# A change to a kernel

A Trainium2 kernel in Tile. Each change is traced through the code before it is run; then its result is given, and at the end why.

## The inputs

From the reference program:

~~~python
D_MODEL = 1024
BATCH = 1
SEQ = 256
DEPTH = 2
DEC_BATCH = 1
DEC_SEQ = 256
PAST_LEN = 128
N_META = 16
GRID_W = 64
BLOCK = 128
PAD = BLOCK - N_META
RET_HEADS = 4
RET_QK_DIM = 128
RET_V_DIM = 256
ATT_HEADS = 8
ATT_KV_HEADS = 2
ATT_HEAD_DIM = 128
D_FF = ((8 * D_MODEL + 3 * 256 - 1) // (3 * 256)) * 256
ROPE_BASE = 10000.0
NORM_EPS = 1e-6
RET_QK_W = RET_HEADS * RET_QK_DIM
RET_V_W = RET_HEADS * RET_V_DIM
ATT_Q_W = ATT_HEADS * ATT_HEAD_DIM
ATT_KV_W = ATT_KV_HEADS * ATT_HEAD_DIM
IN_SPLITS = (RET_QK_W, RET_QK_W, RET_V_W, RET_V_W, ATT_Q_W, ATT_KV_W, ATT_KV_W, D_MODEL, D_MODEL)
IN_WIDTH = RET_QK_W * 2 + RET_V_W * 2 + ATT_Q_W + ATT_KV_W * 2 + D_MODEL * 2
kernel_name = "hybrid_retention_gqa_encoder"
_drawn_inputs = setup_inputs
def setup_inputs(seed: int = 0) -> dict:
    key = jax.random.key(seed)
    ks = jax.random.split(key, 20)
    nrm = jax.random.normal
    base_decay = 5.0 + jnp.arange(RET_HEADS, dtype=jnp.float32)
    return {
        'x_prompt': nrm(ks[0], (BATCH, SEQ, D_MODEL), jnp.float32),
        'x_sample': nrm(ks[1], (DEC_BATCH, DEC_SEQ, D_MODEL), jnp.float32),
        'meta_tokens': nrm(ks[2], (N_META, D_MODEL), jnp.float32),
        'norm_mix': 1.0 + 0.02 * nrm(ks[3], (DEPTH, D_MODEL), jnp.float32),
        'w_in': nrm(ks[4], (DEPTH, D_MODEL, IN_WIDTH), jnp.float32) * D_MODEL ** -0.5,
        'ret_decay': base_decay[None, None, :] + 0.1 * nrm(ks[5], (DEPTH, 2, RET_HEADS), jnp.float32),
        'q_norm': 1.0 + 0.02 * nrm(ks[6], (DEPTH, ATT_HEAD_DIM), jnp.float32),
        'k_norm': 1.0 + 0.02 * nrm(ks[7], (DEPTH, ATT_HEAD_DIM), jnp.float32),
        'w_ret_o': nrm(ks[8], (DEPTH, RET_V_W, D_MODEL), jnp.float32) * RET_V_W ** -0.5,
        'w_att_o': nrm(ks[9], (DEPTH, ATT_Q_W, D_MODEL), jnp.float32) * ATT_Q_W ** -0.5,
        'w_out': nrm(ks[10], (DEPTH, D_MODEL, D_MODEL), jnp.float32) * D_MODEL ** -0.5,
        'norm_ffn': 1.0 + 0.02 * nrm(ks[11], (DEPTH, D_MODEL), jnp.float32),
        'w_ffn_in': nrm(ks[12], (DEPTH, D_MODEL, 2 * D_FF), jnp.float32) * D_MODEL ** -0.5,
        'w_ffn_out': nrm(ks[13], (DEPTH, D_FF, D_MODEL), jnp.float32) * D_FF ** -0.5,
        'norm_final': 1.0 + 0.02 * nrm(ks[14], (D_MODEL,), jnp.float32),
    }
def setup_inputs(seed=0):
    import zlib
    import numpy as np
    out = dict(_drawn_inputs(seed))
    spreads = {}
    factors = {'norm_mix': 2.756, 'q_norm': 8.0, 'k_norm': 8.0, 'norm_ffn': 2.759, 'norm_final': 2.874}
    for name, (base, spread) in spreads.items():
        noise = np.random.default_rng([zlib.crc32(name.encode()), seed]).standard_normal(out[name].shape)
        drawn = base * np.exp(spread * noise) if base else spread * noise
        out[name] = __import__('jax').numpy.asarray(drawn.astype(out[name].dtype))
    for name, factor in factors.items():
        out[name] = (out[name] * factor).astype(out[name].dtype)
    return out
~~~

## The kernel

This version passes the check below.

~~~python
import math
from contextlib import ExitStack
import numpy as np
import concourse.bass as bass
import concourse.tile as tile
from concourse import mybir
from concourse.masks import make_identity
F32 = mybir.dt.float32
F16 = mybir.dt.float16
I32 = mybir.dt.int32
F32R = mybir.dt.float32r
AF = mybir.ActivationFunctionType
ALU = mybir.AluOpType
AX = mybir.AxisListType
PSUM = bass.MemoryType.PSUM
DRAM = bass.MemoryType.DRAM
P = 128
D = 1024
KT = 8
S = 256
M = 16
N = S + M
DEPTH = 2
DFF = 2816
NF = DFF // P
EPS = 1e-6
QSC = 128.0 ** -0.5
GROUPS = ((0, 8), (8, 15), (15, 22))
DW = 16 + 128 + 272
BOTH, WARM, NSOLO = 2, 14, (4, 2)
NST, NK = 3, 4
NWK = ((8, 0, 5), (4, 2, 5))
NAO = ((2, 0, 2), (2, 2, 2), (2, 0, 2), (2, 2, 0))
NW, AHEAD, NTMP, NLIN = 4, 2, ((8, 0), (4, 4)), 3
DV, DS, DT, DO, DR, DN = 1, 3, 3, 2, 2, 1
FQ = (((2, 2), (2, 2), (2, 2), (1, 2), (1, 1), (1, 1), (1, 1), (1, 0)),
      ((4,), (4,), (4,), (4,), (4,), (2,), (2,), (2,)))
W_IN = {}
for _n, _c in (("rq", 4), ("rk", 4), ("rv", 8), ("rg", 8), ("aq", 8), ("ak", 2), ("av", 2), ("gr", 8), ("ga", 8)):
    W_IN[_n] = sum(c for _, c in W_IN.values())
    W_IN[_n] = (W_IN[_n], _c)
W_IN = {k: o for k, (o, _) in W_IN.items()}
NCST = (2 * DEPTH + 1) * KT + 2 * DEPTH + DEPTH * 8
KCH = ((16, 128, 0), (144, 128, 1))
def tables():
    f = np.float32
    lin = np.arange(64, dtype=f) * (f(1) / f(63))
    lin[-1] = 1
    ret_inv = np.power(10000.0, -lin.astype(np.float64)).astype(f)
    ax_inv = (10000.0 ** (-np.arange(32, dtype=np.float64) * 2.0 / 64)).astype(f)
    pos = np.arange(N, dtype=f)
    ra = (pos[:, None] * ret_inv[None, :]).astype(f)
    zeros = np.zeros(M, f)
    rows = np.concatenate([zeros, np.repeat(np.arange(S // 64, dtype=f), 64)])
    cols = np.concatenate([zeros, np.tile(np.arange(64, dtype=f), S // 64)])
    rowa = (rows[:, None] * ax_inv[None, :]).astype(f)
    cola = (cols[:, None] * ax_inv[None, :]).astype(f)
    def cs(a):
        a = a.astype(np.float64).T
        return np.cos(a).astype(f), np.sin(a).astype(f)
    c, s = cs(ra)
    tab = [np.concatenate([c, c]), np.concatenate([s, -s])]
    cr, sr = cs(rowa)
    cc, sc = cs(cola)
    tab += [np.concatenate([cr, cr, cc, cc]), np.concatenate([-sr, sr, -sc, sc])]
    rope = np.ascontiguousarray(np.stack(tab, axis=1))
    w = np.arange(DW, dtype=f)[None, :] - f(144) - np.arange(P, dtype=f)[:, None]
    rel = np.ascontiguousarray(np.stack([np.maximum(w, 0), np.maximum(-w, 0)], axis=1))
    return rope.astype(f), rel.astype(np.float16)
def hybrid_kernel(tc, ctx, a, y_dram):
    nc = tc.nc
    V, A, T, G = nc.vector, nc.scalar, nc.tensor, nc.gpsimd
    const = ctx.enter_context(tc.tile_pool(name="const", bufs=1))
    act = ctx.enter_context(tc.tile_pool(name="act", bufs=1))
    wts = ctx.enter_context(tc.tile_pool(name="wts", bufs=1))
    rows = ctx.enter_context(tc.tile_pool(name="rows", bufs=1))
    sml = ctx.enter_context(tc.tile_pool(name="sml", bufs=24))
    psl = ctx.enter_context(tc.tile_pool(name="psl", bufs=NLIN, space=PSUM))
    pss = ctx.enter_context(tc.tile_pool(name="pss", bufs=1, space=PSUM))
    psa = ctx.enter_context(tc.tile_pool(name="psa", bufs=6 - NLIN, space=PSUM))
    dpool = ctx.enter_context(tc.tile_pool(name="dpool", bufs=1, space=DRAM))
    def f32(t):
        return t.bitcast(F32)
    def lin(name="lin"):
        return psl.tile([P, 512], F32, tag="lin", name=name)
    def att(name="att"):
        return psa.tile([P, 512], F32, tag="att", name=name)
    def tmpt(name):
        return E["tmp"].tile([P, N], F32, tag="t", name=name, bufs=E["nt"][0])
    def small(name, w=1):
        return sml.tile([P, w], F32, tag="s", name=name)
    def grid(tag, dtype, pool=act, n=KT):
        t = pool.tile([P, n, 2, N], dtype, tag=tag, name=tag)
        return [t[:, :, 0], t[:, :, 1], t[:, :, :, M:]]
    def at(g, s, j, c0):
        return g[s][:, j] if s == BOTH else g[s][:, j, c0:]
    def of(ps, s, c0):
        return ps.rearrange("p (s n) -> p s n", s=2) if s == BOTH else ps[:, c0:N]
    def scratch(name, s, c0):
        if s == BOTH:
            return E["tmp"].tile([P, 2, S], F32, tag="t2", name=name, bufs=E["nt"][1])
        return tmpt(name)[:, c0:]
    def tab(i, s, c0, q=slice(None)):
        if s == BOTH:
            t = rope[q, i, M:].unsqueeze(1)
            return t.to_broadcast([t.shape[0], 2, S])
        return rope[q, i, c0:]
    E = {"h": grid("f", F32)}
    def open_tmp(l):
        if l:
            E["ct"].close()
        E["ct"], E["nt"] = ExitStack(), NTMP[l]
        E["tmp"] = E["ct"].enter_context(tc.tile_pool(name=f"tmp{l}", bufs=1))
    open_tmp(0)
    cst = const.tile([P, NCST], F32, name="cst")
    rope = const.tile([P, 4, N], F32, name="rope")
    nc.gpsimd.dma_start(cst, a["cst"])
    ident = const.tile([P, P], F32, name="ident")
    ones = const.tile([P, P], F32, name="ones")
    V.memset(ones, 1.0)
    make_identity(nc, ident)
    lnscb = const.tile([P, 1], F32, name="lnscb")
    V.memset(lnscb, math.log(QSC))
    ng = (2 * DEPTH + 1) * KT
    gains = cst[:, :ng].rearrange("p (g k) -> p g k", k=KT)
    qkg = cst[:, ng:ng + 2 * DEPTH]
    dec = cst[:, ng + 2 * DEPTH:]
    v80s = [const.tile([80, P], F32R, name=f"v80_{i}") for i in range(5)]
    p80s = [const.tile([80, N], F32R, name=f"p80_{i}") for i in range(2)]
    pm80s = [const.tile([80, 64], F32R, name=f"pm80_{i}") for i in range(2)]
    for t in v80s + p80s + pm80s:
        G.memset(f32(t), 0.0)
    turn = {"v": 0, "p": 0, "m": 0}
    def nxt(kind, ring):
        turn[kind] += 1
        return ring[(turn[kind] - 1) % len(ring)]
    lg = const.tile([P, DEPTH * 8], F32, name="lg")
    def decays():
        A.activation(lg, dec, AF.Exp, scale=-math.log(2.0))
        V.tensor_scalar(lg, lg, -1.0, 1.0, ALU.mult, ALU.add)
        A.activation(lg, lg, AF.Ln)
    def unit_ap(key):
        l, kind, j = key
        if kind == "ao":
            return a["w_att_o"][l, j], KT
        if kind == "ro":
            return a["w_ret_o"][l, j], KT
        if kind == "wo":
            return a["w_out"][l, j], KT
        if kind == "fa":
            return a["w_ffn_in"][l, j], KT
        if kind == "fu":
            return a["w_ffn_in"][l, NF + j], KT
        if kind[:2] == "fo":
            f0, f1 = GROUPS[int(kind[2:])]
            return a["w_ffn_out"][l, j][:, f0:f1], f1 - f0
        return a["w_in"][l, W_IN[kind] + j], KT
    wq, wready = [], {}
    def prefetch(n):
        while len(wready) < min(n, len(wq)):
            key = wq[len(wready)]
            ap, kt = unit_ap(key)
            wh = wts.tile([P, KT, P], F32R, tag="wh", name="wh", bufs=NW)
            wl = wts.tile([P, KT, P], F32R, tag="wl", name="wl", bufs=NW)
            for k in range(0, kt, NK):
                n = min(NK, kt - k)
                st = wts.tile([P, NK, P], F32, tag="st", name="wst", bufs=NST)
                nc.sync.dma_start(st[:, :n], ap[:, k:k + n])
                A.copy(wh[:, k:k + n], st[:, :n])
                V.tensor_tensor(wl[:, k:k + n], st[:, :n], f32(wh)[:, k:k + n], ALU.subtract)
            wready[key] = (wh, wl, kt)
    def mm(ps, key, hi, lo, s, c0):
        prefetch(wq.index(key) + 1 + AHEAD)
        wh, wl, kt = wready[key]
        out = of(ps, s, c0)
        for k in range(kt):
            T.matmul(out, wh[:, k], at(hi, s, k, c0), start=(k == 0), stop=False)
            T.matmul(out, wh[:, k], at(lo, s, k, c0), start=False, stop=False)
            T.matmul(out, wl[:, k], at(hi, s, k, c0), start=False, stop=(k == kt - 1))
    def split(dst_hi, dst_lo, src):
        A.copy(dst_hi, src)
        V.tensor_tensor(dst_lo, src, f32(dst_hi), ALU.subtract)
    def tanh(out, ps):
        A.activation(out, ps, AF.Tanh, scale=0.5)
    def mean_eps(x, ss, n):
        V.tensor_scalar(x, ss, 1.0 / n, EPS, ALU.mult, ALU.add)
    def rsqrt(ss, n, c=1.0, rows=P):
        x = small("rx", ss.shape[1])[:rows]
        mean_eps(x, ss, n)
        return newton(x, c)
    def newton(x, c):
        rows, m = x.shape
        r, w = (small(nm, m)[:rows] for nm in ("rr", "rw"))
        f = 0.375 * c
        V.tensor_scalar(r.bitcast(I32), x.bitcast(I32), -0.5, float(0x5F3759DF), ALU.mult, ALU.add)
        V.tensor_tensor(w, r, r, ALU.mult)
        V.scalar_tensor_tensor(w, w, -0.5 * f, x, ALU.mult, ALU.mult)
        V.scalar_tensor_tensor(r, w, 1.5 * f, r, ALU.add, ALU.mult)
        V.tensor_tensor(w, r, r, ALU.mult)
        V.scalar_tensor_tensor(w, w, 1.0 / (f * f), x, ALU.mult, ALU.mult)
        V.scalar_tensor_tensor(w, w, -10.0 / 3, w, ALU.add, ALU.mult)
        V.scalar_tensor_tensor(r, w, 5.0, r, ALU.add, ALU.mult)
        return r
    def colsum(sqs, c0, n, c=1.0, out=None):
        ps = att("css")
        for j, sq in enumerate(sqs):
            T.matmul(ps[:, c0:N], ones, sq, start=(j == 0), stop=(j == len(sqs) - 1))
        r = rows.tile([P, N], F32, tag="r", name="r", bufs=2) if out is None else out
        b = rows.tile([P, S + 32], F32, tag="rb", name="rb")
        nb = 8
        V.transpose(b[:, :S], ps[:, M:N])
        if c0 == 0:
            nb = 9
            V.transpose(b[:, S:], ps[:, :32])
        y = rsqrt(b[:, :nb * 32].rearrange("p (b j) -> p b j", j=32)[:, :, 0], n, c)
        if c0 == 0:
            V.transpose(r[:, :32], y[:, 8:9].to_broadcast([P, 32]))
        V.transpose(r[:, M:], y[:, :8].unsqueeze(2).to_broadcast([P, 8, 32]))
        return r
    acc = {}
    def norm_add(s, ht, c0, j):
        sq = scratch("sq", s, c0)
        A.activation(sq, ht, AF.Square)
        if j == 0:
            if s != 1:
                acc["t"] = rows.tile([P, 2, N], F32, tag="acc", name="acc")[:, :, c0:]
            if s != BOTH:
                acc[s] = [acc["t"][:, s]]
            else:
                acc[0], acc[1], acc[BOTH] = [acc["t"][:, 0]], [acc["t"][:, 1]], [acc["t"]]
            V.tensor_copy(acc[s][0], sq)
        elif j == KT - 1:
            acc[s].append(sq)
        else:
            V.tensor_tensor(acc[s][0], acc[s][0], sq, ALU.add)
    def norm_apply(s, gi, c0):
        r = colsum(acc.pop(s), c0, D)
        for k in range(KT):
            later(k // 2 if s else 0, norm_split, s, gi, c0, r, k)
        due(slot[0])
    def norm_split(s, gi, c0, r, k):
        t = tmpt("xn")[:, c0:]
        V.scalar_tensor_tensor(t, E["h"][s][:, k, c0:], gains[:, gi, k:k + 1], r[:, c0:], ALU.mult, ALU.mult)
        split(E["xh"][s][:, k, c0:], E["xl"][s][:, k, c0:], t)
    prog, steps, slot = [], [], [0]
    def later(d, f, *args):
        steps.append((slot[0] + d, f, args))
    def due(upto):
        while True:
            i = next((i for i, x in enumerate(steps) if x[0] <= upto), None)
            if i is None:
                return
            _, f, args = steps.pop(i)
            f(*args)
    def flush(kinds):
        while True:
            i = next((i for i, x in enumerate(steps) if x[1] in kinds), None)
            if i is None:
                return
            _, f, args = steps.pop(i)
            f(*args)
    def L(key, s, post):
        prog.append((key, s, post))
    def do(f, *args):
        prog.append((None, f, args))
    def layer(l):
        first = l == 0
        q0 = 0 if first else M
        st = {}
        def m0(s, c0=0):
            return M if first and s else c0
        def open_mixer():
            E["xh"], E["xl"] = grid("xh", F32R), grid("xl", F32R)
        def open_att():
            E["nqk"], E["nqk2"], E["nv"] = NWK[l]
            if not first:
                E["c1"].close()
                open_tmp(l)
            if not first:
                E["oh"], E["ol"] = grid("oh", F32R), grid("ol", F32R)
            E["sg"] = grid("f", F32)
            E["cm"], E["c1"] = ExitStack(), ExitStack()
            mpp = E["cm"].enter_context(tc.tile_pool(name=f"mp{l}", bufs=1))
            E["mp"] = grid("mp", F32, pool=mpp)
            E["wk"] = E["c1"].enter_context(tc.tile_pool(name=f"wka{l}", bufs=1))
            E["rel"] = E["wk"].tile([P, 2, DW], F16, name="rel")
            nc.sync.dma_start(E["rel"], a["rel"])
        def qkt(name):
            return E["wk"].tile([P, 2, N], F32R, tag="qk", name=name, bufs=E["nqk"])
        def qkt2(name):
            return E["wk"].tile([P, 2, 2, S], F32R, tag="qk2", name=name, bufs=E["nqk2"])
        def rope_ret(p, s, c0):
            t, u = scratch("rt", s, c0), scratch("ru", s, c0)
            V.tensor_tensor(t, p, tab(0, s, c0), ALU.mult)
            for a0, b0 in ((0, 64), (64, 0)):
                V.tensor_tensor(u[a0:a0 + 64], p[b0:b0 + 64], tab(1, s, c0, slice(b0, b0 + 64)), ALU.mult)
            V.tensor_tensor(t, t, u, ALU.add)
            return t
        def rope_ax(p, gi, s, c0):
            t, u = scratch("at", s, c0), scratch("au", s, c0)
            for a0, b0 in ((0, 32), (32, 0), (64, 96), (96, 64)):
                A.mul(u[a0:a0 + 32], p[b0:b0 + 32], qkg[b0:b0 + 32, gi:gi + 1])
            V.scalar_tensor_tensor(t, p, qkg[:, gi:gi + 1], tab(2, s, c0), ALU.mult, ALU.mult)
            V.tensor_tensor(u, u, tab(3, s, c0), ALU.mult)
            V.tensor_tensor(t, t, u, ALU.add)
            return t
        def ret_qk(ps, kind, hr, s, c0):
            t = rope_ret(of(ps, s, c0), s, c0)
            if s == BOTH:
                q = qkt2(kind)
                split(q[:, 0], q[:, 1], t)
                for i in range(2):
                    st[kind, i] = q[:, :, i]
                    later(DR + 2 * i, ret_s, i, hr)
                return
            q = qkt(kind)
            split(q[:, 0, c0:], q[:, 1, c0:], t)
            if first:
                if s:
                    A.copy(q[:, :, :M], f32(st[kind, "meta"])[:, :, :M])
                else:
                    st[kind, "meta"] = q
            st[kind, s] = q
            if kind == "rq":
                later(DR, ret_s, s, hr)
        def val1(ps, key):
            vt = tmpt("vt")
            c0 = m0(key[2])
            A.copy(vt[:, c0:], ps[:, c0:N])
            st["vt", key] = vt
            later(DV, val2, key)
        def val2(key):
            vt = st.pop(("vt", key))
            pt = att("vps")
            for c, w, i in KCH:
                T.transpose(pt[:, i * P:(i + 1) * P], vt[:, c:c + w], ident)
            v = E["wk"].tile([P, 2, 2, P], F32R, tag="v", name="v", bufs=E["nv"])
            split(v[:, 0], v[:, 1], pt[:, :2 * P].rearrange("p (c d) -> p c d", c=2))
            if first and key[2]:
                v80 = st.pop(("v80", key[:2]))
            else:
                T.transpose(pt[:M, 2 * P:3 * P], vt[:, :M], ident)
                v80 = nxt("v", v80s)
                mp = pt[:M, 2 * P:3 * P]
                A.copy(v80[0:16], mp)
                A.copy(v80[64:80], mp)
                V.tensor_tensor(v80[32:48], mp, f32(v80)[0:16], ALU.subtract)
                st["v80", key[:2]] = v80
            st["v", key] = (v, v80)
            if key[0] == "r" and key[1] % 2:
                later(DV, ret_o1, key[2], key[1] // 2)
        def pv(ps, v, v80, pt, p80, c0, c1, o=0):
            n = 0
            for i in range(2):
                for vi, pi in ((0, 0), (0, 1), (1, 0)):
                    T.matmul(ps[:, c0:c1], v[:, vi, i], pt[:, pi, i, c0 - o:c1 - o], start=(n == 0), stop=False)
                    n += 1
            T.matmul(ps[:, c0:c1], v80, p80[:, c0:c1], start=False, stop=True)
        def qk_mm(out, lq, c, w, r, r0, r1):
            T.matmul(out, lq[:, 0, c:c + w], r[:, 0, r0:r1], start=True, stop=False)
            T.matmul(out, lq[:, 0, c:c + w], r[:, 1, r0:r1], start=False, stop=False)
            T.matmul(out, lq[:, 1, c:c + w], r[:, 0, r0:r1], start=False, stop=True)
        def att_k1(ps, g, s):
            c0 = m0(s)
            sq = tmpt("ksq")
            A.activation(sq[:, c0:], ps[:, c0:N], AF.Square)
            st["k", g, s] = (rope_ax(ps[:, c0:N], 2 * l + 1, s, c0), sq)
            later(1, att_k2, g, s)
        def att_k2(g, s):
            c0 = m0(s)
            t, sq = st["k", g, s]
            r = colsum([sq[:, c0:]], c0, P)
            V.tensor_tensor(t, t, r[:, c0:], ALU.mult)
            k = qkt("k")
            split(k[:, 0, c0:], k[:, 1, c0:], t)
            if first and s:
                A.copy(k[:, :, :M], f32(st["k", g, 0])[:, :, :M])
            st["k", g, s] = k
        def att_q1(ps, s, hq):
            g, j = divmod(hq, 4)
            sq = scratch("qsq", s, M)
            A.activation(sq, of(ps, s, M), AF.Square)
            if s == BOTH:
                p = of(ps, s, M)
                st["sq", 0], st["sq", 1] = sq[:, 0], sq[:, 1]
                t = rope_ax(p, 2 * l, s, M)
                q = qkt2("q")
                split(q[:, 0], q[:, 1], t)
                for i in range(2):
                    st["q", i, hq] = q[:, :, i]
            else:
                st["sq", s] = sq
                c0 = m0(s, q0)
                t = rope_ax(ps[:, c0:N], 2 * l, s, c0)
                q = qkt("q")
                split(q[:, 0, M:], q[:, 1, M:], t[:, M - c0:])
                if c0 == 0:
                    if j == 0:
                        E["qm", g] = E["wk"].tile([P, 2, 64], F32R, tag="qm", name="qm", bufs=2)
                        E["sqm", g] = E["wk"].tile([P, 64], F32, tag="sqm", name="sqm")
                    qm, sqm = E["qm", g], E["sqm", g]
                    A.activation(sqm[:, j * M:(j + 1) * M], ps[:, :M], AF.Square)
                    split(qm[:, 0, j * M:(j + 1) * M], qm[:, 1, j * M:(j + 1) * M], t[:, :M])
                st["q", s, hq] = q[:, :, M:]
            if s:
                later(1, att_q2, hq, (st["sq", 0], st["sq", 1]))
                for s_ in range(2):
                    later(DS + 3 * s_, att_s, s_, hq)
                    if first and j == 3:
                        later(DS + 3 * s_ + 1, meta_s, s_, g)
        def att_q2(hq, sqs):
            ss = att("qss")
            for s in range(2):
                for i in range(2):
                    o = 4 * s + 2 * i
                    T.matmul(ss[:, o:o + 1], sqs[s][:, i * P:(i + 1) * P], ones[:, :1], start=True, stop=True)
            r = rsqrt(ss[:, :8].rearrange("p (a b) -> p a b", b=2)[:, :, 0], P, QSC)
            for s in range(2):
                st["qr", s, hq] = r[:, 2 * s:2 * s + 2]
        def softmax(sc, m, rows, r):
            mx, nb, sm, rs = (small(nm, m)[:rows] for nm in ("mx", "nb", "sm", "rs"))
            V.tensor_reduce(mx, sc, AX.X, ALU.max)
            V.scalar_tensor_tensor(nb, mx, -1.0, r, ALU.mult, ALU.mult)
            ps = []
            for i in range(m):
                p = tmpt("p")
                A.activation(p[:rows], sc[:, i], AF.Exp, scale=r[:, i:i + 1], bias=nb[:, i:i + 1],
                             accum_out=sm[:, i:i + 1])
                ps.append(p)
            V.reciprocal(rs, sm)
            for i in range(m):
                V.tensor_scalar(ps[i][:rows], ps[i][:rows], rs[:, i:i + 1], None, ALU.mult)
            return ps
        def att_s(s, hq):
            q, r = st.pop(("q", s, hq)), st.pop(("qr", s, hq))
            sc = pss.tile([P, 2, 512], F32, tag="sc", name="sc")
            for i in range(2):
                qk_mm(sc[:, i, :N], q, i * P, P, st["k", hq // 4, s], 0, N)
            st["p", s, hq] = softmax(sc[:, :, :N], 2, P, r)
            later(DT, att_t, s, hq)
        def att_t(s, hq):
            ps = st.pop(("p", s, hq))
            pt = E["wk"].tile([P, 2, 2, N - q0], F32R, tag="pt", name="pt", bufs=2)
            p80 = nxt("p", p80s)
            tp = att("ptp")
            for c, w, i in KCH:
                for j in range(2):
                    o = i * S + j * P
                    T.transpose(tp[:, o:o + P], ps[j][:, c:c + w], ident)
            split(pt[:, 0, :, M - q0:], pt[:, 1, :, M - q0:], tp.rearrange("p (c q) -> p c q", c=2))
            tp = att("ptm")
            for j in range(2):
                T.transpose(tp[:M, j * P:(j + 1) * P], ps[j][:, :M], ident)
            A.copy(p80[0:16, M:], tp[:M, :S])
            A.copy(p80[32:48, M:], tp[:M, :S])
            V.tensor_tensor(p80[64:80, M:], tp[:M, :S], f32(p80)[0:16, M:], ALU.subtract)
            st["pt", s, hq] = (pt, p80)
            later(DO, att_o, s, hq)
        def att_o(s, hq):
            pt, p80 = st.pop(("pt", s, hq))
            po = att("po")
            pv(po, *st["v", ("a", hq // 4, s)], pt, p80, M, N, q0)
            split(E["oh"][s][:, hq, M:], E["ol"][s][:, hq, M:], po[:, M:N])
        def meta_s(s, g):
            if s == 0:
                ss = att("mss")
                T.matmul(ss[:64, 0:1], E["sqm", g], ones[:, :1], start=True, stop=True)
                st["mr", g] = rsqrt(ss[:64, 0:1], P, QSC, rows=64)
            r = st["mr", g]
            sc = pss.tile([P, 2, 512], F32, tag="sc", name="msc")[:64, :1, :N]
            qk_mm(sc[:, 0], E["qm", g], 0, 64, st["k", g, s], 0, N)
            st["mp", s, g] = softmax(sc, 1, 64, r)[0]
            later(DT, meta_t, s, g)
        def meta_t(s, g):
            p = st.pop(("mp", s, g))
            tp = att("mtp")
            for c, w, i in KCH:
                T.transpose(tp[:, i * 64:(i + 1) * 64], p[:64, c:c + w], ident[:64, :64])
            T.transpose(tp[:M, 128:192], p[:64, :M], ident[:64, :64])
            ptm = E["wk"].tile([P, 2, 2, 64], F32R, tag="ptm", name="ptm", bufs=1)
            split(ptm[:, 0], ptm[:, 1], tp[:, :P].rearrange("p (c d) -> p c d", c=2))
            p80 = nxt("m", pm80s)
            A.copy(p80[0:16], tp[:M, 128:192])
            A.copy(p80[32:48], tp[:M, 128:192])
            V.tensor_tensor(p80[64:80], tp[:M, 128:192], f32(p80)[0:16], ALU.subtract)
            st["mpt", s, g] = (ptm, p80)
            later(DO, meta_o, s, g)
        def meta_o(s, g):
            ptm, p80 = st.pop(("mpt", s, g))
            po = att("mpo")
            pv(po, *st["v", ("a", g, s)], ptm, p80, 0, 64)
            for j in range(4):
                split(E["oh"][s][:, 4 * g + j, :M], E["ol"][s][:, 4 * g + j, :M], po[:, j * M:(j + 1) * M])
        def fin_rg(ps, s, j):
            c0 = m0(s, q0)
            p, t, u = of(ps, s, c0), scratch("gt", s, c0), at(E["sg"], s, j, c0)
            tanh(t, p)
            V.scalar_tensor_tensor(u, t, 1.0, p, ALU.add, ALU.mult)
            if first and s and j == KT - 1:
                G.tensor_copy(E["sg"][1][:, :, :M], E["sg"][0][:, :, :M])
        def fin_ga(ps, s, j):
            c0 = m0(s, q0)
            p = of(ps, s, c0)
            if ("r", s) in st:
                t = tmpt("gs")[:, c0:]
                V.tensor_tensor(t, p, st["r", s][:, c0:], ALU.mult)
                p = t
            tanh(at(E["mp"], s, j, c0), p)
            if first and s and j == KT - 1:
                G.tensor_copy(E["mp"][1][:, :, :M], E["mp"][0][:, :, :M])
        def fin_ao(ps, s, j):
            m = at(E["mp"], s, j, q0)
            V.scalar_tensor_tensor(m, m, 1.0, of(ps, s, q0), ALU.add, ALU.mult)
        def ret_d(hr):
            rel = E["rel"]
            dm = E["wk"].tile([P, DW], F32, tag="dm", name="dm")
            V.tensor_scalar(dm, rel[:, 1], lg[:, l * 8 + 4 + hr:l * 8 + 5 + hr], None, ALU.mult)
            V.scalar_tensor_tensor(dm, rel[:, 0], lg[:, l * 8 + hr:l * 8 + 1 + hr], dm, ALU.mult, ALU.add)
            A.activation(dm, dm, AF.Exp, bias=lnscb)
            st["dm", hr] = dm
        def ret_s(s, hr):
            q, k, dm = st.pop(("rq", s)), st.pop(("rk", s)), st["dm", hr]
            pt = E["wk"].tile([P, 2, 2, N - q0], F32R, tag="pt", name="rpt", bufs=2)
            p80 = nxt("p", p80s)
            for c, w, i in KCH:
                sc = att("rsc")
                qk_mm(sc[:, q0:N], k, c, w, q, 0, N - q0)
                t = tmpt("rs")
                b0 = 144 - c
                V.tensor_tensor(t[:, q0:], sc[:, q0:N], dm[:, b0 + q0:b0 + N], ALU.mult)
                split(pt[:, 0, i], pt[:, 1, i], t[:, q0:])
            sc = att("rsm")
            qk_mm(sc[:M, q0:N], k, 0, M, q, 0, N - q0)
            t = tmpt("rsmt")
            V.tensor_tensor(t[:M, q0:], sc[:M, q0:N], dm[:M, 144 + q0:144 + N], ALU.mult)
            A.copy(p80[0:16, q0:], t[:M, q0:])
            A.copy(p80[32:48, q0:], t[:M, q0:])
            V.tensor_tensor(p80[64:80, q0:], t[:M, q0:], f32(p80)[0:16, q0:], ALU.subtract)
            st["rpt", s] = (pt, p80)
        def ret_o1(s, hr):
            pt, p80 = st.pop(("rpt", s))
            sqs = []
            for i in range(2):
                po = att("rpo")
                pv(po, *st.pop(("v", ("r", 2 * hr + i, s))), pt, p80, q0, N, q0)
                g = E["sg"][s][:, 2 * hr + i, q0:]
                sqs.append(tmpt("rsq")[:, q0:])
                A.activation(sqs[i], po[:, q0:N], AF.Square)
                V.tensor_tensor(g, g, po[:, q0:N], ALU.mult)
            V.tensor_tensor(sqs[0], sqs[0], sqs[1], ALU.add)
            later(DN, ret_o2, s, hr, sqs[0])
        def ret_o2(s, hr, sq):
            r = colsum([sq], q0, 2 * P, 0.5)
            for i in range(2):
                g = E["sg"][s][:, 2 * hr + i, q0:]
                V.tensor_tensor(g, g, r[:, q0:], ALU.mult)
            if hr == 3:
                retg(s, hr)
        def open_o():
            E["oh"], E["ol"] = grid("oh", F32R), grid("ol", F32R)
        def retg(s, hr):
            j = 2 * hr
            split(E["oh"][s][:, j:j + 2, q0:], E["ol"][s][:, j:j + 2, q0:], E["sg"][s][:, j:j + 2, q0:])
        def close_ret():
            E["c1"].close()
            E["c1"] = E["cm"].enter_context(ExitStack())
            wk = E["c1"].enter_context(tc.tile_pool(name=f"wkm{l}", bufs=1))
            E["mh"], E["ml"] = grid("mh", F32R, pool=wk), grid("ml", F32R, pool=wk)
        def load_h():
            E["h"] = grid("f", F32)
            for s in range(2):
                if first:
                    nc.gpsimd.dma_start(E["h"][s], a["x"][s])
                else:
                    nc.gpsimd.dma_start(E["h"][s][:, :, M:], E["hd"][s])
        def fin_gr(ps, s, j):
            c0 = m0(s, q0)
            t = scratch("th", s, 0 if first else M)
            st["th", s, j] = t
            tanh(t if s == BOTH else t[:, c0 - N:], of(ps, s, c0))
            if first and s:
                G.tensor_copy(t[:, :M], st["th", 0, j][:, :M])
        def fin_ro(ps, s, j):
            t = st["th", s, j]
            V.scalar_tensor_tensor(t, t, 1.0, of(ps, s, q0), ALU.add, ALU.mult)
            V.tensor_tensor(t, t, at(E["mp"], s, j, q0), ALU.add)
            split(at(E["mh"], s, j, q0), at(E["ml"], s, j, q0), t)
        def fin_wo(ps, s, j):
            hh = at(E["h"], s, j, q0)
            V.scalar_tensor_tensor(hh, of(ps, s, q0), 0.5, hh, ALU.mult, ALU.add)
            norm_add(s, hh, q0, j)
            if j == KT - 1:
                if s == 0:
                    later(1, open_ffn)
                later(1, norm_apply, s, DEPTH + l, q0)
        def open_ffn():
            E["cm"].close()
            E["c1"] = ExitStack()
            E["wk"] = E["c1"].enter_context(tc.tile_pool(name=f"wkf{l}", bufs=1))
            E["xh"], E["xl"] = grid("xh", F32R), grid("xl", F32R)
        def open_group(gi):
            n = GROUPS[gi][1] - GROUPS[gi][0]
            pool, tg = ((act, "o"), (E["wk"], "g"))[gi % 2]
            E["g", gi] = grid(tg + "h", F32R, pool=pool, n=n), grid(tg + "l", F32R, pool=pool, n=n)
        def fin_fa(ps, s, f):
            st["fa", s, f] = ps
        def fin_fu(pu, s, f):
            gi = next(i for i, (f0, f1) in enumerate(GROUPS) if f0 <= f < f1)
            i = f - GROUPS[gi][0]
            pa = of(st.pop(("fa", s, f)), s, q0)
            t = scratch("ft", s, q0)
            tanh(t, pa)
            V.scalar_tensor_tensor(t, t, 1.0, pa, ALU.add, ALU.mult)
            V.tensor_tensor(t, t, of(pu, s, q0), ALU.mult)
            gh, gl = E["g", gi]
            split(at(gh, s, i, q0), at(gl, s, i, q0), t)
        def fin_fo(ps, s, j, last):
            hh = at(E["h"], s, j, q0)
            V.scalar_tensor_tensor(hh, of(ps, s, q0), 0.5, hh, ALU.mult, ALU.add)
            if last:
                norm_add(s, hh, q0, j)
            if last and j == KT - 1:
                if l == DEPTH - 1:
                    later(1, final, s)
                else:
                    if s == 0:
                        E["hd"] = dpool.tile([2, P, KT, S], F32, name="hd")
                        later(1, open_mixer)
                    nc.gpsimd.dma_start(E["hd"][s], E["h"][s][:, :, M:])
                    later(1, norm_apply, s, l + 1, 0)
                    if s == 1:
                        later(1, layers[l + 1])
        X = lambda: (E["xh"], E["xl"])
        O = lambda: (E["oh"], E["ol"])
        MM = lambda: (E["mh"], E["ml"])
        def U(kind, j, s, rhs, c0, post, *args, bank=lin):
            L((l, kind, j), s, (rhs, c0, post, args, bank))
        pair = (0, 1) if first else (BOTH,)
        fillers = []
        for kind, rhs, post in (("rg", X, fin_rg), ("ga", X, fin_ga), ("ao", O, fin_ao)):
            for j in range(KT):
                if kind == "ga" and j < NSOLO[l]:
                    continue
                for s in pair:
                    fillers.append((kind, j, s, rhs, q0 if kind == "ao" else m0(s, q0), post, s, j))
        def F(n):
            while n > 0 and fillers:
                f = fillers.pop(0)
                U(*f)
                n -= len(pair) % 2 + 1
        def open_first():
            open_mixer()
            E["uh"], E["ul"] = grid("oh", F32R), grid("ol", F32R)
            st["rt"] = rows.tile([P, 2, N], F32, tag="acc", name="r0")
        def x_split(s):
            c0, prev = m0(s), None
            for k in range(KT):
                h, g = E["h"][s][:, k, c0:], gains[:, l, k:k + 1]
                A.mul(E["uh"][s][:, k, c0:], h, g)
                V.scalar_tensor_tensor(E["ul"][s][:, k, c0:], h, g, f32(E["uh"][s])[:, k, c0:],
                                       ALU.mult, ALU.subtract)
        def x_scale(s):
            c0 = m0(s)
            sqs = []
            for k in range(KT):
                sq = tmpt("xsq")[:, c0:]
                A.activation(sq, E["h"][s][:, k, c0:], AF.Square)
                sqs.append(sq)
            st["r", s] = colsum(sqs, c0, D, out=st["rt"][:, s])
        def close_first():
            for s in range(2):
                del st["r", s]
            E["oh"], E["ol"] = grid("oh", F32R), grid("ol", F32R)
        layers[l] = open_att
        def KV(g):
            for s in range(2):
                U("ak", g, s, X, m0(s), att_k1, g, s)
            for s in range(2):
                U("av", g, s, X, m0(s), val1, ("a", g, s))
        def Q(hq):
            for s in pair:
                U("aq", hq, s, X, m0(s, q0), att_q1, s, hq)
                F(FQ[l][hq][s % 2])
        UX = lambda: (E["uh"], E["ul"])
        if first:
            do(open_first)
            do(x_split, 0)
            do(open_att)
            for s in range(2):
                for j in range(NSOLO[0]):
                    U("ga", j, s, UX, m0(s), lambda ps, *args: later(1, fin_ga, ps, *args), s, j)
                    if j == 0:
                        do(x_scale, s)
                        for k in range(KT):
                            do(lambda s=s, k=k: later(1 + k // 2, norm_split, s, l, m0(s), st["r", s], k))
                        if s == 0:
                            do(x_split, 1)
            do(later, 1, close_first)
            do(later, 8, decays)
            KV(0)
        else:
            for s in range(2):
                U("ak", 0, s, X, 0, att_k1, 0, s)
                U("ga", 0, s, X, q0, fin_ga, s, 0)
                U("av", 0, s, X, 0, val1, ("a", 0, s))
                U("ga", 1, s, X, q0, fin_ga, s, 1)
        for hq in range(8):
            if hq == 3:
                KV(1)
            Q(hq)
        while fillers and fillers[0][0] != "ao":
            F(1)
        do(ret_d, 0)
        def rv(j):
            for s in range(2):
                U("rv", j, s, X, m0(s), val1, ("r", j, s))
        for hr in range(4):
            for s in range(2):
                U("rk", hr, s, X, m0(s), ret_qk, "rk", hr, s, m0(s))
            if hr == 0:
                rv(0)
                do(flush, (att_s, att_t, att_o, meta_s, meta_t, meta_o))
            for s in pair:
                U("rq", hr, s, X, m0(s, q0), ret_qk, "rq", hr, s, m0(s, q0))
            F(NAO[hr][0])
            if hr < 3:
                do(ret_d, hr + 1)
            if hr:
                rv(2 * hr)
                F(NAO[hr][1])
                if hr == 3:
                    do(open_o)
                    for h in range(3):
                        for s in range(2):
                            do(later, 2 * h + s, retg, s, h)
            rv(2 * hr + 1)
            F(NAO[hr][2])
        for i in range(0, KT, 2):
            for s in pair:
                for j in (i, i + 1):
                    U("gr", j, s, X, m0(s, q0), fin_gr, s, j)
            if i == 0:
                do(due, 1 << 30)
                do(close_ret)
                do(load_h)
            for s in pair:
                for j in (i, i + 1):
                    U("ro", j, s, O, q0, fin_ro, s, j)
        def out(kind, rhs, post, *args):
            for js, ss in (((0, 1), pair), ((2, 3), pair), ((4, 5, 6, 7), range(2))):
                for s in ss:
                    for j in js:
                        U(kind, j, s, rhs, q0, post, s, j, *args)
        out("wo", MM, fin_wo)
        for gi, (f0, f1) in enumerate(GROUPS):
            do(open_group, gi)
            fs = list(range(f0, f1))
            blocks = [(fs[:2], range(2))] + [([f], pair) for f in fs[2:]] if gi == 0 else [([f], pair) for f in fs]
            for b, ss in blocks:
                for s in ss:
                    for f in b:
                        U("fa", f, s, X, q0, fin_fa, s, f)
                        U("fu", f, s, X, q0, fin_fu, s, f, bank=att)
            out(f"fo{gi}", (lambda gi: lambda: E["g", gi])(gi), fin_fo, gi == 2)
    def final(s):
        r = colsum(acc.pop(s), M, D)
        for k in range(0, KT, 2):
            later(k // 2 if s == 0 else 0, final_out, s, k, r)
    def final_out(s, k, r):
        for i in (k, k + 1):
            y = E["h"][s][:, i, M:]
            V.scalar_tensor_tensor(y, y, gains[:, 2 * DEPTH, i:i + 1], r[:, M:], ALU.mult, ALU.mult)
        q = nc.sync if k % 4 else nc.scalar
        q.dma_start(y_dram[s, :, k:k + 2], E["h"][s][:, k:k + 2, M:])
    layers = {}
    for l in range(DEPTH):
        layer(l)
    do(due, 1 << 30)
    do(lambda: (E["c1"].close(), E["ct"].close()))
    for op in prog:
        if op[0] is not None and op[0] not in wq:
            wq.append(op[0])
    ps = att("warm")
    for i in range(WARM):
        T.matmul(ps[:, :P], ones, ones, start=True, stop=True)
    prefetch(1)
    for k in range(0, KT, 2):
        nc.sync.dma_start(E["h"][0][:, k:k + 2], a["x"][0, :, k:k + 2])
    prefetch(2)
    nc.sync.dma_start(rope, a["rope"])
    for k in range(0, KT, 4):
        nc.sync.dma_start(E["h"][1][:, k:k + 4], a["x"][1, :, k:k + 4])
    for key, f, rest in prog:
        if key is None:
            f(*rest)
        else:
            rhs, c0, post, args, bank = rest
            hi, lo = rhs()
            ps = bank(key[1])
            mm(ps, key, hi, lo, f, c0)
            slot[0] += 2 if f == BOTH else 1
            post(ps, *args)
            due(slot[0])
    due(1 << 30)
def kernel(**inputs):
    import concourse.bacc as bacc
    from concourse.bass_utils import run_bass_kernel_spmd
    v = {k: np.asarray(x) for k, x in inputs.items()}
    def units(w):
        l, k, n = w.shape
        return np.ascontiguousarray(w.reshape(l, k // P, P, n // P, P).transpose(0, 3, 2, 1, 4))
    def cols(g):
        return g.reshape(-1, KT, P).transpose(2, 0, 1)
    rope, rel = tables()
    x = np.stack([np.concatenate([v["meta_tokens"], v[n][0]]) for n in ("x_prompt", "x_sample")])
    host = {
        "x": x.reshape(2, N, KT, P).transpose(0, 3, 2, 1),
        "cst": np.concatenate([
            np.concatenate([cols(v["norm_mix"]), cols(v["norm_ffn"]), cols(v["norm_final"])], axis=1).reshape(P, -1),
            np.stack([v["q_norm"], v["k_norm"]], axis=1).reshape(2 * DEPTH, P).T,
            np.broadcast_to(v["ret_decay"].reshape(1, DEPTH * 8), (P, DEPTH * 8))], axis=1),
        "rope": rope,
        "rel": rel,
    }
    for name in ("w_in", "w_ret_o", "w_att_o", "w_out", "w_ffn_in", "w_ffn_out"):
        host[name] = units(v[name])
    nc = bacc.Bacc("TRN2", target_bir_lowering=False, num_devices=1)
    arrays, aps = {}, {}
    for name, arr in host.items():
        arrays["in_" + name] = np.ascontiguousarray(arr)
        aps[name] = nc.dram_tensor("in_" + name, arr.shape, mybir.dt.from_np(arr.dtype), kind="ExternalInput").ap()
    y_dram = nc.dram_tensor("out_y", (2, P, KT, S), F32, kind="ExternalOutput").ap()
    with tile.TileContext(nc) as tc, ExitStack() as ctx:
        hybrid_kernel(tc, ctx, aps, y_dram)
    r = run_bass_kernel_spmd(nc, [arrays], core_ids=[0])
    y = r.results[0]["out_y"].transpose(0, 3, 2, 1).reshape(2, S, D)
    return np.ascontiguousarray(y[0:1]), np.ascontiguousarray(y[1:2])
~~~

## The check

Each version is built for the chip and then run in the instruction-level simulator with its race detector on. The run must end, and the outputs must be finite and agree with the reference within bounds. A version can fail by a data race, a semaphore race, a deadlock, NaN or inf, wrong values, a read of memory that it has not written, or a refusal by the build. The simulator fills memory that was never written with NaN and refuses most reads of bytes that still belong to an earlier tile. Tile gives a tile its slot at its first write; tiles of one tag take their slots in the order in which the code first writes them, while other ready work may be reordered; a deadlock over slots is found when the kernel is built.

## Change 1, to the kernel above

~~~diff
--- before.py
+++ after.py
@@ -27,14 +27,14 @@
 QSC = 128.0 ** -0.5
 GROUPS = ((0, 8), (8, 15), (15, 22))
 DW = 16 + 128 + 272
-BOTH, WARM, NSOLO = 2, 14, (4, 2)
+BOTH, WARM, NSOLO = 2, 14, 4
 NST, NK = 3, 4
-NWK = ((8, 0, 5), (4, 2, 5))
+NWK = ((7, 0, 5), (4, 2, 4))
 NAO = ((2, 0, 2), (2, 2, 2), (2, 0, 2), (2, 2, 0))
 NW, AHEAD, NTMP, NLIN = 4, 2, ((8, 0), (4, 4)), 3
 DV, DS, DT, DO, DR, DN = 1, 3, 3, 2, 2, 1
 FQ = (((2, 2), (2, 2), (2, 2), (1, 2), (1, 1), (1, 1), (1, 1), (1, 0)),
-      ((4,), (4,), (4,), (4,), (4,), (2,), (2,), (2,)))
+      ((4,), (4,), (4,), (2,), (2,), (2,), (2,), (2,)))
 W_IN = {}
 for _n, _c in (("rq", 4), ("rk", 4), ("rv", 8), ("rg", 8), ("aq", 8), ("ak", 2), ("av", 2), ("gr", 8), ("ga", 8)):
     W_IN[_n] = sum(c for _, c in W_IN.values())
@@ -233,14 +233,22 @@
             acc[s].append(sq)
         else:
             V.tensor_tensor(acc[s][0], acc[s][0], sq, ALU.add)
-    def norm_apply(s, gi, c0):
-        r = colsum(acc.pop(s), c0, D)
-        for k in range(KT):
-            later(k // 2 if s else 0, norm_split, s, gi, c0, r, k)
-        due(slot[0])
-    def norm_split(s, gi, c0, r, k):
+    def u_split(s, k, gi, c0):
+        h, uh, g = at(E["h"], s, k, c0), at(E["uh"], s, k, c0), gains[:, gi, k:k + 1]
+        A.mul(uh, h, g)
+        V.scalar_tensor_tensor(at(E["ul"], s, k, c0), h, g, f32(uh), ALU.mult, ALU.subtract)
+    def norm_scale(s, sqs, c0):
+        if s == 0:
+            rt = rows.tile([P, 2, N], F32, tag="rn", name="rn")
+            E["r"] = [rt[:, 0], rt[:, 1], rt[:, :, M:]]
+        colsum(sqs, c0, D, out=E["r"][s])
+    def scale(s, c0):
+        return E["r"][s] if s == BOTH else E["r"][s][:, c0:]
+    def open_u(tag):
+        E["uh"], E["ul"] = grid(tag + "h", F32R), grid(tag + "l", F32R)
+    def norm_split(s, gi, c0, k):
         t = tmpt("xn")[:, c0:]
-        V.scalar_tensor_tensor(t, E["h"][s][:, k, c0:], gains[:, gi, k:k + 1], r[:, c0:], ALU.mult, ALU.mult)
+        V.scalar_tensor_tensor(t, E["h"][s][:, k, c0:], gains[:, gi, k:k + 1], E["r"][s][:, c0:], ALU.mult, ALU.mult)
         split(E["xh"][s][:, k, c0:], E["xl"][s][:, k, c0:], t)
     prog, steps, slot = [], [], [0]
     def later(d, f, *args):
@@ -269,15 +277,13 @@
         st = {}
         def m0(s, c0=0):
             return M if first and s else c0
-        def open_mixer():
-            E["xh"], E["xl"] = grid("xh", F32R), grid("xl", F32R)
+        tx, to = (("x", "o"), ("o", "x"))[l]
         def open_att():
             E["nqk"], E["nqk2"], E["nv"] = NWK[l]
             if not first:
                 E["c1"].close()
                 open_tmp(l)
-            if not first:
-                E["oh"], E["ol"] = grid("oh", F32R), grid("ol", F32R)
+            E["xh"], E["xl"] = grid(tx + "h", F32R), grid(tx + "l", F32R)
             E["sg"] = grid("f", F32)
             E["cm"], E["c1"] = ExitStack(), ExitStack()
             mpp = E["cm"].enter_context(tc.tile_pool(name=f"mp{l}", bufs=1))
@@ -501,9 +507,9 @@
         def fin_ga(ps, s, j):
             c0 = m0(s, q0)
             p = of(ps, s, c0)
-            if ("r", s) in st:
+            if E["scaled"]:
                 t = tmpt("gs")[:, c0:]
-                V.tensor_tensor(t, p, st["r", s][:, c0:], ALU.mult)
+                V.tensor_tensor(t, p, E["r"][s][:, c0:], ALU.mult)
                 p = t
             tanh(at(E["mp"], s, j, c0), p)
             if first and s and j == KT - 1:
@@ -557,7 +563,7 @@
             if hr == 3:
                 retg(s, hr)
         def open_o():
-            E["oh"], E["ol"] = grid("oh", F32R), grid("ol", F32R)
+            E["oh"], E["ol"] = grid(to + "h", F32R), grid(to + "l", F32R)
         def retg(s, hr):
             j = 2 * hr
             split(E["oh"][s][:, j:j + 2, q0:], E["ol"][s][:, j:j + 2, q0:], E["sg"][s][:, j:j + 2, q0:])
@@ -588,48 +594,47 @@
         def fin_wo(ps, s, j):
             hh = at(E["h"], s, j, q0)
             V.scalar_tensor_tensor(hh, of(ps, s, q0), 0.5, hh, ALU.mult, ALU.add)
+            u_split(s, j, DEPTH + l, q0)
             norm_add(s, hh, q0, j)
             if j == KT - 1:
-                if s == 0:
-                    later(1, open_ffn)
-                later(1, norm_apply, s, DEPTH + l, q0)
+                later(1, norm_scale, s, acc.pop(s), q0)
         def open_ffn():
             E["cm"].close()
             E["c1"] = ExitStack()
             E["wk"] = E["c1"].enter_context(tc.tile_pool(name=f"wkf{l}", bufs=1))
-            E["xh"], E["xl"] = grid("xh", F32R), grid("xl", F32R)
         def open_group(gi):
             n = GROUPS[gi][1] - GROUPS[gi][0]
             pool, tg = ((act, "o"), (E["wk"], "g"))[gi % 2]
             E["g", gi] = grid(tg + "h", F32R, pool=pool, n=n), grid(tg + "l", F32R, pool=pool, n=n)
         def fin_fa(ps, s, f):
-            st["fa", s, f] = ps
+            st["fa", s, f] = t = scratch("fa", s, q0)
+            V.tensor_tensor(t, of(ps, s, q0), scale(s, q0), ALU.mult)
         def fin_fu(pu, s, f):
             gi = next(i for i, (f0, f1) in enumerate(GROUPS) if f0 <= f < f1)
             i = f - GROUPS[gi][0]
-            pa = of(st.pop(("fa", s, f)), s, q0)
-            t = scratch("ft", s, q0)
-            tanh(t, pa)
-            V.scalar_tensor_tensor(t, t, 1.0, pa, ALU.add, ALU.mult)
+            ta, t = st.pop(("fa", s, f)), scratch("ft", s, q0)
+            tanh(t, ta)
+            V.scalar_tensor_tensor(t, t, 1.0, ta, ALU.add, ALU.mult)
+            V.tensor_tensor(t, t, scale(s, q0), ALU.mult)
             V.tensor_tensor(t, t, of(pu, s, q0), ALU.mult)
             gh, gl = E["g", gi]
             split(at(gh, s, i, q0), at(gl, s, i, q0), t)
         def fin_fo(ps, s, j, last):
             hh = at(E["h"], s, j, q0)
             V.scalar_tensor_tensor(hh, of(ps, s, q0), 0.5, hh, ALU.mult, ALU.add)
-            if last:
-                norm_add(s, hh, q0, j)
-            if last and j == KT - 1:
+            if not last:
+                return
+            if l < DEPTH - 1:
+                u_split(s, j, l + 1, q0)
+            norm_add(s, hh, q0, j)
+            if j == KT - 1:
                 if l == DEPTH - 1:
                     later(1, final, s)
-                else:
-                    if s == 0:
-                        E["hd"] = dpool.tile([2, P, KT, S], F32, name="hd")
-                        later(1, open_mixer)
-                    nc.gpsimd.dma_start(E["hd"][s], E["h"][s][:, :, M:])
-                    later(1, norm_apply, s, l + 1, 0)
-                    if s == 1:
-                        later(1, layers[l + 1])
+                    return
+                if s == 0:
+                    E["hd"] = dpool.tile([2, P, KT, S], F32, name="hd")
+                nc.gpsimd.dma_start(E["hd"][s], E["h"][s][:, :, M:])
+                later(1, norm_scale, s, acc.pop(s), q0)
         X = lambda: (E["xh"], E["xl"])
         O = lambda: (E["oh"], E["ol"])
         MM = lambda: (E["mh"], E["ml"])
@@ -639,7 +644,7 @@
         fillers = []
         for kind, rhs, post in (("rg", X, fin_rg), ("ga", X, fin_ga), ("ao", O, fin_ao)):
             for j in range(KT):
-                if kind == "ga" and j < NSOLO[l]:
+                if kind == "ga" and j < NSOLO:
                     continue
                 for s in pair:
                     fillers.append((kind, j, s, rhs, q0 if kind == "ao" else m0(s, q0), post, s, j))
@@ -649,16 +654,8 @@
                 U(*f)
                 n -= len(pair) % 2 + 1
         def open_first():
-            open_mixer()
-            E["uh"], E["ul"] = grid("oh", F32R), grid("ol", F32R)
-            st["rt"] = rows.tile([P, 2, N], F32, tag="acc", name="r0")
-        def x_split(s):
-            c0, prev = m0(s), None
-            for k in range(KT):
-                h, g = E["h"][s][:, k, c0:], gains[:, l, k:k + 1]
-                A.mul(E["uh"][s][:, k, c0:], h, g)
-                V.scalar_tensor_tensor(E["ul"][s][:, k, c0:], h, g, f32(E["uh"][s])[:, k, c0:],
-                                       ALU.mult, ALU.subtract)
+            E["scaled"] = True
+            open_att()
         def x_scale(s):
             c0 = m0(s)
             sqs = []
@@ -666,12 +663,10 @@
                 sq = tmpt("xsq")[:, c0:]
                 A.activation(sq, E["h"][s][:, k, c0:], AF.Square)
                 sqs.append(sq)
-            st["r", s] = colsum(sqs, c0, D, out=st["rt"][:, s])
+            norm_scale(s, sqs, c0)
         def close_first():
-            for s in range(2):
-                del st["r", s]
-            E["oh"], E["ol"] = grid("oh", F32R), grid("ol", F32R)
-        layers[l] = open_att
+            E["scaled"] = False
+            open_o()
         def KV(g):
             for s in range(2):
                 U("ak", g, s, X, m0(s), att_k1, g, s)
@@ -683,27 +678,25 @@
                 F(FQ[l][hq][s % 2])
         UX = lambda: (E["uh"], E["ul"])
         if first:
-            do(open_first)
-            do(x_split, 0)
-            do(open_att)
-            for s in range(2):
-                for j in range(NSOLO[0]):
-                    U("ga", j, s, UX, m0(s), lambda ps, *args: later(1, fin_ga, ps, *args), s, j)
-                    if j == 0:
-                        do(x_scale, s)
+            do(open_u, to)
+            for k in range(KT):
+                do(u_split, 0, k, l, 0)
+        do(open_first)
+        for s in range(2):
+            for j in range(NSOLO):
+                U("ga", j, s, UX, m0(s, q0), lambda ps, *args: later(first, fin_ga, ps, *args), s, j)
+                if first and j == 0:
+                    do(x_scale, s)
+                    if s == 0:
                         for k in range(KT):
-                            do(lambda s=s, k=k: later(1 + k // 2, norm_split, s, l, m0(s), st["r", s], k))
-                        if s == 0:
-                            do(x_split, 1)
-            do(later, 1, close_first)
+                            do(u_split, 1, k, l, M)
+                if j == s:
+                    for k in range(KT):
+                        do(later, 1 + k // 2, norm_split, s, l, m0(s), k)
+        do(later, 1, close_first)
+        if first:
             do(later, 8, decays)
-            KV(0)
-        else:
-            for s in range(2):
-                U("ak", 0, s, X, 0, att_k1, 0, s)
-                U("ga", 0, s, X, q0, fin_ga, s, 0)
-                U("av", 0, s, X, 0, val1, ("a", 0, s))
-                U("ga", 1, s, X, q0, fin_ga, s, 1)
+        KV(0)
         for hq in range(8):
             if hq == 3:
                 KV(1)
@@ -751,7 +744,9 @@
                 for s in ss:
                     for j in js:
                         U(kind, j, s, rhs, q0, post, s, j, *args)
+        do(open_u, "x")
         out("wo", MM, fin_wo)
+        do(open_ffn)
         for gi, (f0, f1) in enumerate(GROUPS):
             do(open_group, gi)
             fs = list(range(f0, f1))
@@ -759,8 +754,10 @@
             for b, ss in blocks:
                 for s in ss:
                     for f in b:
-                        U("fa", f, s, X, q0, fin_fa, s, f)
-                        U("fu", f, s, X, q0, fin_fu, s, f, bank=att)
+                        U("fa", f, s, UX, q0, fin_fa, s, f)
+                        U("fu", f, s, UX, q0, fin_fu, s, f, bank=att)
+            if gi == 2:
+                do(open_u, "x")
             out(f"fo{gi}", (lambda gi: lambda: E["g", gi])(gi), fin_fo, gi == 2)
     def final(s):
         r = colsum(acc.pop(s), M, D)
@@ -772,7 +769,6 @@
             V.scalar_tensor_tensor(y, y, gains[:, 2 * DEPTH, i:i + 1], r[:, M:], ALU.mult, ALU.mult)
         q = nc.sync if k % 4 else nc.scalar
         q.dma_start(y_dram[s, :, k:k + 2], E["h"][s][:, k:k + 2, M:])
-    layers = {}
     for l in range(DEPTH):
         layer(l)
     do(due, 1 << 30)
~~~

### Trace

1. The hunks, in order.
 - Constants: `NSOLO` becomes 4 for both layers, `NWK` drops one `qk` slot in layer 0 and one `v` slot in layer 1, and `FQ[1]` shrinks.
 - Norm helpers: `norm_apply` goes. `u_split`, `norm_scale` (tag `rn` in `rows`), `scale` and `open_u` arrive, and `norm_split` reads `E["r"]`.
 - `open_att` now opens the x grids itself, with tags `tx`/`to` swapped by layer.
 - `fin_ga` tests `E["scaled"]`, and `open_o` uses `to`.
 - `fin_wo` and `fin_fo` write `uh`/`ul` and queue `norm_scale` one slot later. `open_ffn` loses its x grids.
 - `fin_fa` copies its PSUM bank into scratch, scaled, and `fin_fu` multiplies by the scale again.
 - `x_split`, `layers` and `open_mixer` go. `open_first` and `close_first` change.
 - The start of a layer is one loop of solo `ga` units with `later(1 + k // 2, norm_split, ...)` under `if j == s`, then `KV(0)`.
 - `open_u("x")` precedes `wo` and the last `fo`. `do(open_ffn)` becomes immediate, and `fa`/`fu` read `UX`.

2. Space, layer 0. Tag `rn` is 2·272·4 = 2176 bytes. One `qk` tile is 2·272·4 = 2176 bytes, and `NWK[0]` gives one up. The sum is unchanged.

3. Space, layer 1, in bytes per partition with 32-byte rounding.
 - act: 5·17408 = 87040.
 - wts: 32768 + 6144 = 38912.
 - rows: 5504 + 2176 = 7680.
 - const: 10976. sml: 24·64 = 1536. tmp1: 4352 + 8192 = 12544. mp: 17408.
 - wka1: 1664 + 8704 + 8192 + 8192 + 8192 + 1664 = 36608.
 - The total is 212704. The Trainium skill's page on SBUF gives about 208 KiB usable, which is 212992. It fits with little to spare.

4. Fillers, layer 1. There are 8 `rg`, 4 `ga` and 8 `ao`. `FQ[1]` sums to 22, each `BOTH` unit counts 2, so 11 are popped. One `ga` is left for `while fillers and fillers[0][0] != "ao"`. No `ao` is drawn early.

5. Tag rotation. Layer 0 puts u on `o`, then X on `x`. `close_first` opens a new `o` grid, whose first write (`att_o`) comes after the last `UX` matmul. `do(open_u, "x")` before `wo` reuses X's slot after the last `gr` unit. Before `fo2` it replaces the u grid whose last readers are the `fa`/`fu` units. Layer 1 takes X on `o`, whose former tile (group 2, `act`) was last read in `fo2`. Each rotation closes.

6. FFN algebra. `fin_fa` leaves r·a, `fin_fu` forms (tanh(ra/2)+1)·ra·r·u, and `0.5` follows in `fin_fo`. That equals the old value. `V.tensor_tensor` there has one PSUM input and one SBUF input, which the PSUM page allows. `E["r"][1]` exists before the first `fa` for s = 1: `norm_scale` for s = 1 fires in the `due` after the first `fa` of s = 0.

7. Is `E["r"]` ready for the `ga` posts? In layer 0, s = 0, `fin_ga` is queued one slot later and `x_scale` runs straight after the j = 0 unit. In layer 1, `later(first, ...)` has d = 0, and `r[0]` was made during the s = 1 units of `fo2`. `r[1]` is made in the `due` after the first `ga`. `close_first` is appended after the last `fin_ga`, so `scaled` is still true there. This closes.

8. Does `norm_scale(1)` use a closed pool? At the end of layer 0, `fin_fo` pops `acc[1]`, a list holding `sq` from pool `tmp0`, and queues the call one slot on. The next entry is `do(open_first)`, whose `open_att` runs `open_tmp(1)` and closes `tmp0`. The `colsum` matmul then reads `sq` after the close. Formerly `norm_apply` stood before `layers[l + 1]` in the queue. No tmp1 tile is traced before that read. How the builder treats a read after its pool's close is not shown, so this remains a risk, not a finding.

9. Are all eight `norm_split` pieces of X written before `KV(0)` reads them? The main loop per unit is `mm(...)`, `slot[0] += ...`, `post(...)`, `due(slot[0])`, so a step due at slot t is traced after the matmuls of the unit that reaches t.
 - s = 0: the steps are queued after j = 0, at slot 1 when starting from 0. They are due at slots 2, 3, 4, 5. Units j = 1, 2, 3 and (s = 1, j = 0) reach 2 to 5. X for s = 0 is complete at slot 5.
 - s = 1: `if j == s` is true only at j = 1, which reaches slot 6. k = 0,1 are due at 7; k = 2,3 at 8; k = 4,5 at 9; k = 6,7 at 10.
 - Unit (s = 1, j = 2) reaches 7, and j = 3 reaches 8. `ak` s = 0 reaches 9. `ak` s = 1 calls `mm` while `slot[0]` is 9, and only afterwards becomes 10 and runs k = 6,7.

10. Check against the former code. There the s = 1 steps were queued after j = 0, at slot 5, due at 6 to 9. Units j = 1, 2, 3 and `ak` s = 0 reached 6 to 9, so the split was complete just before `ak` s = 1. The new condition moves it one unit later with no unit added between. The count therefore differs by exactly one slot.

11. Could another call flush the steps first? `due(slot[0])` inside the old `norm_apply` is deleted. `flush` and `do(due, 1 << 30)` come much later. `prefetch` inside `mm` traces only weight loads and the splits of the weights. `close_first`, due at 9, opens a grid and flushes nothing. Nothing writes the pieces earlier.

12. What does `ak` s = 1 read in layer 0? `T.matmul(out, wh[:, k], at(hi, s, k, c0), ...)` with k = 6 and 7 reads `xh[1][:, 6, 16:]` and `xh[1][:, 7, 16:]`, and the same of `xl`. The grid was opened in `open_att` on tag `xh`. The initial u grid is on `oh`, so this memory has no earlier writer. The tile has its slot through the s = 0 writes, but those 256 columns of two k tiles are unwritten. Tile's dependency tracking follows traced order, so the later `norm_split` writes wait behind this read rather than serving it. Every schedule reads unwritten bytes.

13. Layer 1 repeats the same count with X on `oh`, where the bytes of an earlier tile would remain.

14. Ranking. The layer 0 read of `xh`/`xl` for s = 1, k = 6,7 is certain and comes within the first ten units. The closed-pool read of `sq` is only possible and comes much later. The forecast is a read of memory never written; its NaN would also spread into the first k head of the second sequence, but the read itself comes first.

Verdict before the run: it reads memory that it has not written, or goes out of bounds (chance of passing: 4 in 100).

### Result

The version read memory that it had not written, or went out of bounds.

~~~text
RuntimeError: Attempt to read data for sbuf tensor xh_196 (id: 40) accessed memory that's uninitialized
~~~

## Trying a fix

Steps 9, 10 and 12 found this fault: the message's `xh_196` is the layer 0 X grid on tag `xh`, still uninitialized in k = 6, 7 of s = 1 when `ak` reads it. `if j == s:` is at fault. Step 8's closed-pool `sq` is mended too.

~~~diff
--- before.py
+++ after.py
@@ -230,6 +230,4 @@
                 acc[0], acc[1], acc[BOTH] = [acc["t"][:, 0]], [acc["t"][:, 1]], [acc["t"]]
             V.tensor_copy(acc[s][0], sq)
-        elif j == KT - 1:
-            acc[s].append(sq)
         else:
             V.tensor_tensor(acc[s][0], acc[s][0], sq, ALU.add)
@@ -691,5 +689,5 @@
                         for k in range(KT):
                             do(u_split, 1, k, l, M)
-                if j == s:
+                if j == 0:
                     for k in range(KT):
                         do(later, 1 + k // 2, norm_split, s, l, m0(s), k)
~~~

With `j == 0` the s = 1 pieces are queued at slot 5 and due at 6 to 9, so `ak` s = 0 reaches 9 before `ak` s = 1 reads; layer 1 counts alike, with `r[1]` already made. Adding the last square into `acc`, a `rows` tile, leaves `norm_scale` nothing in closed `tmp0`. No space is added, and the sum is only reordered. Remaining risk: a fault in layer 1 or the feed-forward part that the early stop hid. Chance of passing: 83 in 100.

The patched version passed the check.

The patch cures the fault: the run confirms that `if j == 0:` has the s = 1 pieces written before `ak` reads them. The patched version was not run on a chip. The need for removing the `elif` branch is not proven. It gives up only the one-unit delay that `if j == s:` brought for s = 1; the last square now waits for a Vector add into `acc`. The printed code shows no other place to mend.

## Why change 1 failed

The deciding rule is the order of the main loop: steps due at a slot are traced after the matmuls of the unit that reaches it. Before the change, layer 0 queued after j = 0, and layer 1 had the four s = 0 units `ak`, `ga`, `av` and `ga` before `ak` s = 1, and the `due` calls after them traced all eight pieces. A chip would be harmed: the matmuls would take whatever SBUF held there (not run).

The trace in hindsight. The forecast was right. Step 9 decided it, and its slots recount correctly; steps 10 to 12 confirm it.

Step 5 is false for layer 1: "reuses X's slot after the last `gr` unit" holds in layer 0 only. In layer 1 X is on `o`, and `open_u("x")` takes the slot of the O grid, last read by the `ro` units; the rotation still closes.

The space sum of step 3 recounts to 212704. Step 8 left the read of `sq` after `tmp0` closes as a risk. The patched version removes that read, so its passing does not settle whether the read was a fault. But step 8's "is not shown" overlooks the kernel above, which passes with such an access: in its first `ak` unit of layer 1, `att_k1` puts `sq` and `t` in `tmp0`, the `due` of that unit runs `open_att`, which closes `tmp0`, and `att_k2` uses both one slot later. Step 13, the same shortfall in layer 1, was not reached by the failing run; the patched line mends both layers.

To carry over. When a change moves the point where deferred writes are queued by unit count, recount the slot of the last write against the first unit that reads it. Note whether steps due at a slot are traced before or after that unit's matmuls.
